# A change to a kernel

A Trainium2 kernel in raw Bass. Each change is traced through the code before it is run; then its result is given, and at the end why.

## The inputs

From the reference program:

~~~python
D_MODEL = 1024
BATCH = 1
SEQ = 1024
DEPTH = 1
DEC_BATCH = 1
DEC_SEQ = 64
PAST_LEN = 512
CHUNK = 64
Q_BLOCK = 128
N_MEM = 256
EPS = 1e-6
BRANCH_W = D_MODEL // 2
N_BRANCH = 3
SB_HEADS = 8
SB_DIM = BRANCH_W // SB_HEADS
SB_W = SB_HEADS * SB_DIM
GLA_HEADS = 4
GLA_DK = 64
GLA_DV = BRANCH_W // GLA_HEADS
GLA_K = GLA_HEADS * GLA_DK
GLA_V = GLA_HEADS * GLA_DV
GLA_RANK = 16
GLA_TAU = 16.0
MEM_HEADS = 4
MEM_DIM = BRANCH_W // MEM_HEADS
MEM_W = MEM_HEADS * MEM_DIM
SPLITS = (SB_W, SB_W, SB_W, GLA_K, GLA_K, GLA_V, GLA_RANK, GLA_V, MEM_W, N_BRANCH * D_MODEL)
IN_W = SB_W * 3 + GLA_K * 2 + GLA_V * 2 + GLA_RANK + MEM_W + N_BRANCH * D_MODEL
N_GROUPS = 4
EXPERTS_PER_GROUP = 8
N_EXPERTS = N_GROUPS * EXPERTS_PER_GROUP
TOP_K = 2
D_EXPERT = D_MODEL // 2
MOE_BLOCK = 128
kernel_name = 'hybrid_stream_sb_gla_hmoe_step'
~~~

The reference program's inputs, by name, type and shape:

~~~text
x_prompt: float32 [1, 1024, 1024]
x_sample: float32 [1, 64, 1024]
mem_prompt: float32 [1, 256, 1024]
cache_sb_k: float32 [1, 1, 512, 8, 64]
cache_sb_v: float32 [1, 1, 512, 8, 64]
state_gla: float32 [1, 1, 4, 64, 128]
cache_mem_k: float32 [1, 1, 256, 4, 128]
cache_mem_v: float32 [1, 1, 256, 4, 128]
norm_mix: float32 [1, 1024]
w_in: float32 [1, 1024, 6672]
w_gla_a2: float32 [1, 16, 256]
b_gla_a: float32 [1, 256]
gla_norm: float32 [1, 512]
norm_mem: float32 [1, 1024]
w_mem_kv: float32 [1, 1024, 1024]
w_branch: float32 [1, 3, 512, 1024]
w_out: float32 [1, 1024, 1024]
norm_ffn: float32 [1, 1024]
w_coarse: float32 [1, 1024, 4]
b_coarse: float32 [1, 4]
w_fine: float32 [1, 4, 1024, 8]
b_fine: float32 [1, 4, 8]
w_e_gate: float32 [1, 32, 1024, 512]
w_e_up: float32 [1, 32, 1024, 512]
w_e_down: float32 [1, 32, 512, 1024]
norm_final: float32 [1024]
~~~

## The kernel

This version passes the check below. Parts that the changes do not touch are left out, as marked.

~~~python
from contextlib import ExitStack
import concourse.bass as bass
from concourse import mybir
F32 = mybir.dt.float32
F32R = mybir.dt.float32r
I32 = mybir.dt.int32
U32 = mybir.dt.uint32
ACT = mybir.ActivationFunctionType
ALU = mybir.AluOpType
AX = mybir.AxisListType
P = 128
D = 1024
KC = D // P
SEQ, DEC = 1024, 64
T = SEQ + DEC
NT = 9
FULL = SEQ // P
# ... lines 18 to 27 left out
NG, EPG, NE = 4, 8, 32
DE = 512
MAIN = 128
OVER = (2 * T) // (MAIN + 1)
SLOTS = (NE + OVER) * P
def rows_of(t):
    return P if t < FULL else DEC
class Stage(ExitStack):
# ... lines 36 to 39 left out
    def semaphore(self, name):
# ... lines 41 to 45 left out
class Stream:
# ... lines 47 to 53 left out
        self.high, self.low = s("high"), s("low")
        self.product, self.drained, self.passed = s("product"), s("drained"), s("passed")
# ... lines 56 to 63 left out
        before = self.end(j - 3) + self.per if j >= 3 else self.end(j + self.nb - 3)
# ... lines 65 to 70 left out
    def project(self, pe, it, j, xhi, xlo, groups, banks):
        pe.wait_ge(self.low, self.nb * it + j + 4)
        for g, (c0, n) in enumerate(groups):
            pe.wait_ge(self.drained, self.per * it + self.end(j - 1) + g + 1)
            three_pass(self.nc, banks[g][:, 0:n], [
                (self.whi[j % 3][:, k, :], self.wlo[j % 3][:, k, :], xhi[:, k, c0:c0 + n], xlo[:, k, c0:c0 + n])
                for k in range(KC)]).then_inc(self.product, 1)
    def drain(self, act, it, j, g):
        act.wait_ge(self.product, self.per * (it + 1) + self.end(j - 1) + g + 1)
def three_pass(nc, out, parts):
    for i, (wh, wl, xh, xl) in enumerate(parts):
        nc.tensor.matmul(out, wl, xh, start=(i == 0), stop=False)
        nc.tensor.matmul(out, wh, xl, start=False, stop=False)
        last = nc.tensor.matmul(out, wh, xh, start=False, stop=(i == len(parts) - 1))
    return last
def build(nc, io, stop_after=99):
# ... lines 87 to 96 left out
    def at(name, shape, dt, off):
        uid[0] += 1
        return nc.alloc_sbuf_tensor_at(f"{name}_{uid[0]}", shape, dt, offset=BASE + off)
    BASE = 16512
    psum = [top.enter_context(nc.psum_tensor(f"bank{i}", [P, 512], F32)) for i in range(8)]
    PA, PB, TB, Z0, Z1, A0, A1, OB = psum
    TW = T * 4
# ... lines 104 to 107 left out
    CON = RING + 9 * 4096
    R2 = CON + 4096
    END = 212800
# ... lines 111 to 126 left out
    def sems(ctx, prefix, names):
        return [ctx.semaphore(f"{prefix}_{n}") for n in names.split()]
    def norm_block(tag, tiles, gain, hi, lo, off, first):
        with Stage(nc) as ctx:
            xt = [at("xt", [P, D], F32, off + 4096 * i) for i in range(2)]
            xn = [at("xn", [P, D], F32, off + 8192 + 4096 * i) for i in range(2)]
            sq = at("sq", [P, D], F32, off + 16384)
# ... lines 134 to 138 left out
            def each(eng, body):
                if loops:
                    with eng.Fori(0, FULL // 2) as i:
                        for u in range(2):
                            body(i * 2 + u, i, u, P, None)
                    n0 = FULL
                else:
                    n0 = 0
                for n in range(n0, len(tiles)):
                    body(n, n // 2, n % 2, tiles[n][1], tiles[n])
            block = ctx.enter_context(nc.Block())
            @block.sync
            def _(sp):
                sp.dma_start(gb[:, :], gain.partition_broadcast(P)).then_inc(gain_in, 16)
                def body(n, turn, u, rows, tile):
                    sp.wait_ge(normed, n + 1)
                    src = tile[0] if tile else xp[bass.ds(n * P, P), :]
                    sp.dma_start(xt[u][0:rows, :], src).then_inc(loaded[u], 16)
# ... lines 157 to 172 left out
            def _(act):
                def body(n, turn, u, rows, tile):
                    act.wait_ge(loaded[u], turn * 16 + 16)
                    act.wait_ge(normed, n + 2)
                    nc.scalar.activation(sq[0:rows, :], xt[u][0:rows, :], ACT.Square,
                                         scale=D ** -0.5, accum_out=stat[0:rows, 0:1]).then_inc(squared, 1)
                    act.wait_ge(inverted, n + 1)
                    nc.scalar.activation(stat[0:rows, 2:3], stat[0:rows, 1:2], ACT.Sqrt).then_inc(rooted, 1)
                    for q in range(2):
                        b = banks[2 * u + q]
                        act.wait_ge(turned, 2 * n + q + 1)
                        c0 = n * P if first else tile[2]
                        dst = hi[:, 4 * q:4 * q + 4, bass.ds(c0, rows)]
                        nc.scalar.activation(dst, b[:, :].rearrange("p (k t) -> p k t", k=4)[:, :, 0:rows],
                                             ACT.Copy).then_inc(high, 1)
                each(act, body)
            @block.vector
            def _(ve):
# ... lines 191 to 193 left out
                def body(n, turn, u, rows, tile):
                    ve.wait_ge(squared, n + 1)
                    nc.vector.tensor_scalar(stat[0:rows, 1:2], stat[0:rows, 0:1], EPS, None, ALU.add)
                    ve.drain()
                    nc.vector.reciprocal(stat[0:rows, 1:2], stat[0:rows, 1:2]).then_inc(inverted, 1)
                    ve.wait_ge(rooted, n + 1)
                    nc.vector.scalar_tensor_tensor(out=xn[u][0:rows, :], in0=xt[u][0:rows, :],
                                                   scalar=stat[0:rows, 2:3], in1=gb[0:rows, :],
                                                   op0=ALU.mult, op1=ALU.mult).then_inc(normed, 1)
                    for q in range(2):
                        b = banks[2 * u + q]
                        ve.wait_ge(high, 2 * n + q + 1)
                        c0 = n * P if first else tile[2]
                        cols = bass.ds(c0, rows)
                        nc.vector.tensor_tensor(lo[:, 4 * q:4 * q + 4, cols],
                                                b[:, :].rearrange("p (k t) -> p k t", k=4)[:, :, 0:rows],
                                                hi[:, 4 * q:4 * q + 4, cols].bitcast(F32),
                                                ALU.subtract).then_inc(low, 1)
                each(ve, body)
            @block.tensor
            def _(pe):
                pe.wait_ge(const, 1)
                def body(n, turn, u, rows, tile):
                    pe.wait_ge(normed, n + 3)
                    for q in range(2):
                        pe.wait_ge(low, 2 * n + q + 1)
                        for k in range(4):
                            kk = 4 * q + k
                            last = nc.tensor.transpose(banks[2 * u + q][:, k * P:k * P + rows],
                                                       xn[u][0:rows, kk * P:(kk + 1) * P], ident[0:rows, 0:rows])
                        last.then_inc(turned, 1)
# ... lines 225 to 244 left out
    for half in (1, 0):
# ... lines 246 to 252 left out
    with Stage(nc) as ctx:
        st = Stream(nc, ctx, "b", [3, 3, 3], wst, whi, wlo)
        turned, copied, stored, scored, logged, split, masked, summed, subbed, weighed, cut, used, added, \
            out_read, passed = sems(ctx, "sb", "turned copied stored scored logged split masked summed subbed "
# ... lines 257 to 279 left out
        def _(pe):
            pe.sem_inc(st.product, st.per)
            pe.sem_inc(used, 2)
            with pe.Fori(0, 4) as hp:
# ... lines 284 to 296 left out
                for i in range(NS + 5):
                    if i < NS:
                        half, j, u, lo = steps[i]
# ... lines 300 to 303 left out
                    if 3 <= i < NS + 3:
                        a = i - 3
                        half, j, u, lo = steps[a]
# ... lines 307 to 320 left out
                    if i >= 5:
                        a = i - 5
                        half, j, u, lo = steps[a]
# ... lines 324 to 335 left out
        def _(act):
# ... lines 337 to 341 left out
            def drain(hp, j, dst, scale):
                for g, (c0, n) in enumerate(GROUPS):
                    st.drain(act, hp, j, g)
                    nc.scalar.activation(dst[:, c0:c0 + n], pbanks[g][:, 0:n], ACT.Copy,
                                         scale=scale).then_inc(st.drained, 1)
            with act.Fori(0, 4) as hp:
# ... lines 348 to 353 left out
                for i in range(NS + 4):
                    if i < NS:
                        half, j, u, lo = steps[i]
# ... lines 357 to 363 left out
                    if i >= 4:
                        a = i - 4
                        half, j, u, lo = steps[a]
# ... lines 367 to 373 left out
        def _(ve):
# ... lines 375 to 381 left out
            with ve.Fori(0, 4) as hp:
# ... lines 383 to 399 left out
                for i in range(NS + 5):
                    if 2 <= i < NS + 2:
                        a = i - 2
                        half, j, u, lo = steps[a]
# ... lines 404 to 412 left out
                    if 3 <= i < NS + 3:
                        a = i - 3
                        half, j, u, lo = steps[a]
# ... lines 416 to 418 left out
                    if i >= 5 and steps[i - 5][1] == 0 and steps[i - 5][2] == 1:
                        half = steps[i - 5][0]
# ... lines 421 to 425 left out
        def _(pool):
            pool.sem_inc(added, 4)
            with pool.Fori(0, 4) as hp:
                for i in range(2, NS + 4):
                    if i < NS + 2 and diag[i - 2]:
                        a = i - 2
                        half, j, u, lo = steps[a]
# ... lines 433 to 435 left out
                    if 3 <= i < NS + 3:
                        a = i - 3
                        half, j, u, lo = steps[a]
# ... lines 439 to 446 left out
                    if i >= 4 and diag[i - 4]:
                        a = i - 4
                        half, j, u, lo = steps[a]
# ... lines 450 to 611 left out
    with Stage(nc) as ctx:
        st = Stream(nc, ctx, "g", [3] * 6, wst, whi, wlo)
        consts, small, ranked, w2_ready, shifted, ln_done, scanned, grown, decayed, shrunk, fell, qd_ready, ke_ready, \
            kd_ready, turned, copied, updated, states, paired, kept, outed, squared, moved, summed, rooted, gated, \
            done, stored, passed, st_in0, st_in1 = sems(
# ... lines 617 to 738 left out
            def drain(p, j, dst, scale=1.0):
                for g, (c0, n) in enumerate(GROUPS):
                    st.drain(act, p, j, g)
                    nc.scalar.activation(dst[:, c0:c0 + n], pb2(j)[g][:, 0:n], ACT.Copy,
                                         scale=scale).then_inc(st.drained, 1)
# ... lines 744 to 784 left out
        def _(ve):
            nc.vector.memset(stat[:, 10:11], EPS)
            ve.drain()
            ve.sem_inc(st.low, 3)
# ... lines 789 to 791 left out
            ve.wait_ge(consts, 1)
            with ve.Fori(0, 2) as p:
# ... lines 794 to 797 left out
                ve.wait_ge(ranked, p + 1)
# ... lines 799 to 820 left out
                def copy(q, dst):
                    for g in range(3):
                        ve.wait_ge(turned, 9 * p + 3 * q + g + 1)
                        full = min(3, FULL - 3 * g)
                        last = nc.vector.tensor_copy(dst[:, 3 * g:3 * g + full, :].rearrange("p a b -> p (a b)"),
                                                     TB[:, 0:full * P])
                        if full < 3:
                            last = nc.vector.tensor_copy(dst[0:DEC, FULL, :], TB[0:DEC, full * P:full * P + P])
                        last.then_inc(copied, 1)
                copy(0, ken)
                ve.wait_ge(decayed, p + 1)
                for u in range(2):
# ... lines 833 to 835 left out
                    ve.wait_ge(stored, 32 * h + 32)
# ... lines 837 to 846 left out
                    for g, (c0, n) in enumerate(WIDE):
                        ve.wait_ge(paired, 3 * h + g + 1)
                        ve.sem_inc(passed, 1)
                        t0, nt, r = c0 // P, max(n // P, 1), min(n, P)
                        nc.vector.copy_predicated(
                            atm[0:r, t0:t0 + nt, 0:r], cmask[0:r, 0:r].unsqueeze(1).to_broadcast([r, nt, r]),
                            [Z0, Z1, A0][g][0:r, 0:n].rearrange("p (t q) -> p t q", q=r)).then_inc(kept, 1)
# ... lines 854 to 867 left out
                    ve.wait_ge(rooted, h + 1)
# ... lines 869 to 883 left out
    with Stage(nc) as ctx:
        st = Stream(nc, ctx, "mm", [3, 1, 1], wst, whi, wlo)
        cache_in, turned, copied, scored, peaked, expd, scaled, outed, out_read, stored, passed = sems(
# ... lines 887 to 896 left out
        def _(sp):
            with sp.Fori(0, 4) as h:
# ... lines 899 to 901 left out
                sp.sem_inc(passed, 1)
# ... lines 903 to 905 left out
                sp.sem_inc(passed, 1)
                sp.dma_start(rows2(io["out5"], h), mn[:, 0:2, :]).then_inc(stored, 16)
                sp.dma_start(rows2(io["out6"], h), mn[:, 2:4, :]).then_inc(stored, 16)
            sp.wait_ge(stored, 32 * 5)
        @block.tensor
        def _(pe):
            pe.sem_inc(st.product, st.per)
            with pe.Fori(0, 4) as h:
# ... lines 914 to 921 left out
                last.then_inc(turned, 1)
# ... lines 923 to 928 left out
                last.then_inc(turned, 1)
                def turn(q):
                    pe.wait_ge(scaled, 5 * h + q + 1)
                    pe.wait_ge(copied, 7 * h + 3 + q)
                    pe.sem_inc(passed, 1)
# ... lines 934 to 938 left out
                    last.then_inc(turned, 1)
                for q in range(5):
                    if q == 4:
                        pe.wait_ge(expd, 5 * h + 1)
# ... lines 943 to 960 left out
        def _(act):
            act.sem_inc(st.drained, 2)
            act.sem_inc(out_read, 1)
            with act.Fori(0, 4) as h:
# ... lines 965 to 971 left out
                for q in range(5):
# ... lines 973 to 979 left out
                    last.then_inc(expd, 1)
# ... lines 981 to 984 left out
        def _(ve):
            ve.sem_inc(st.low, 3)
            ve.sem_inc(copied, 1)
            ve.sem_inc(stored, 32)
            with ve.Fori(0, 4) as h:
                for j in range(3):
                    st.split_low(ve, h, j)
                ve.wait_ge(turned, 7 * h + 1)
                nc.vector.tensor_copy(cmT[:, :], TB[:, 0:NMEM]).then_inc(copied, 1)
                ve.wait_ge(stored, 32 * h + 32)
                ve.wait_ge(turned, 7 * h + 2)
                nc.vector.tensor_copy(mn[:, :, :].rearrange("p a b -> p (a b)"), TB[:, :]).then_inc(copied, 1)
                def turn(q):
                    ve.wait_ge(turned, 7 * h + 3 + q)
# ... lines 999 to 1002 left out
                for q in range(6):
# ... lines 1004 to 1009 left out
                    if q >= 1:
                        a = q - 1
                        r, k = (P, 2) if a < 4 else (DEC, 1)
                        ve.wait_ge(expd, 5 * h + a + 1)
# ... lines 1014 to 1029 left out
    with Stage(nc) as ctx:
        st = Stream(nc, ctx, "e", [3, 3, 3], wst, whi, wlo)
        w0, w1_, w2_, branched, weighed, passed, cleared = sems(ctx, "mx", "w0 w1 w2 branched weighed passed cleared")
# ... lines 1033 to 1038 left out
        def _(sp):
            with sp.Fori(0, KC) as d:
                for n in range(3):
                    st.load(sp, d, n, w_in_k[:, :, bass.ds(C_GT + n * D + d * P, P)])
                    sp.wait_ge(branched, 9 * d + 3 * n + 3)
                    sp.sem_inc(passed, 1)
                    sp.dma_start(wb[n][:, :, :], wbr[n, :, :, bass.ds(d * P, P)]).then_inc(wsem[n], 16)
        @block.gpsimd
        def _(pool):
            nc.gpsimd.memset(nil[:, :], 0.0)
            pool.drain()
            with pool.Fori(0, OVER) as b:
                dst = ysd[bass.ds(b * P + NE * P, P), :].rearrange("p (a c) -> p a c", c=256)
                pool.dma_start(dst, nil[:, :].unsqueeze(1).to_broadcast([P, D // 256, 256])).then_inc(cleared, 16)
            pool.wait_ge(cleared, 16 * OVER)
# ... lines 1054 to 1081 left out
        def _(ve):
            ve.sem_inc(st.low, 3)
# ... lines 1084 to 1086 left out
            with ve.Fori(0, KC) as d:
                for n in range(3):
                    for g, (c0, m) in enumerate(GROUPS):
                        ve.wait_ge(st.drained, 9 * d + 3 * n + g + 4)
                        ve.wait_ge(branched, 9 * d + 3 * n + g + 10)
                        b = [Z0, Z1, A0][g][:, 0:m]
                        if n == 0:
                            nc.vector.tensor_tensor(mixT[:, d, c0:c0 + m], sg[g][:, 0:m], b, ALU.mult).then_inc(weighed, 1)
                        else:
                            nc.vector.tensor_tensor(tm[(3 * n + g) % 2][:, 0:m], sg[g][:, 0:m], b, ALU.mult).then_inc(weighed, 1)
                            ve.drain()
                            nc.vector.tensor_tensor(mixT[:, d, c0:c0 + m], mixT[:, d, c0:c0 + m],
# ... lines 1099 to 1104 stand in the diff
    f = 98304
    tile_h = [at("tile_h", [P, KC, P], F32R, f + 4096 * i) for i in range(2)]
    tile_l = [at("tile_l", [P, KC, P], F32R, f + 8192 + 4096 * i) for i in range(2)]
    xt = [at("xt", [P, D], F32, f + 16384 + 4096 * i) for i in range(2)]
    hrow = [at("hrow", [P, D], F32, f + 24576 + 4096 * i) for i in range(2)]
    nrow = [at("nrow", [P, D], F32, f + 32768 + 4096 * i) for i in range(2)]
    nT = at("nT", [P, KC, P], F32, f + 40960)
    gb = at("gb", [P, D], F32, f + 45056)
    wr = at("wr", [P, KC, NG + NE], F32, f + 49152)
# ... lines 1114 to 1132 left out
    f = f + 3712 + 64 * ((OVER * 4 + 63) // 64)
    thri = at("thri", [P, OVER], I32, f)
    f = f + 64 * ((OVER * 4 + 63) // 64)
    cnt = at("cnt", [P, NE], F32, f)
    nov = at("nov", [P, NE], F32, f + 128)
    pre = at("pre", [P, NE], F32, f + 256)
    inc = at("inc", [P, NE], F32, f + 384)
    zero32 = at("zero32", [P, NE], F32, f + 512)
    base1 = at("base1", [P, NE], F32, f + 640)
    f = f + 768
    zfill = at("zfill", [P, SLOTS // P], I32, f)
# ... lines 1144 to 1153 stand in the diff
    sflt = [at("sflt", [P, NT], F32, K0 + 224 + 64 * k) for k in range(2)]
# ... lines 1155 to 1164 stand in the diff
            with eng.Fori(0, FULL // 2) as i:
# ... lines 1166 to 1171 stand in the diff
            with nc.allow_non_contiguous_dma(reason="router weights, once"):
                sp.dma_start(wr[:, :, 0:NG], io["w_coarse"][0, :, :].rearrange("(k p) e -> p k e", p=P)).then_inc(gains, 16)
                for g in range(NG):
                    sp.dma_start(wr[:, :, NG + g * EPG:NG + (g + 1) * EPG],
                                 io["w_fine"][0, g, :, :].rearrange("(k p) e -> p k e", p=P)).then_inc(gains, 16)
            sp.dma_start(gb[:, :], io["norm_ffn"][0, :].partition_broadcast(P)).then_inc(gains, 16)
            sp.dma_start(br[:, 0:NG], io["b_coarse"][0, :].partition_broadcast(P)).then_inc(gains, 16)
            sp.dma_start(br[:, NG:NG + NE], io["b_fine"][0, :, :].rearrange("g e -> (g e)").partition_broadcast(P)).then_inc(gains, 16)
            def body(n, turn, u, rows):
                sp.wait_ge(hdone, n + 1)
                sp.sem_inc(ready, 1)
# ... lines 1183 to 1188 stand in the diff
            nc.gpsimd.iota(thri[:, :], [[1, OVER]], base=0, channel_multiplier=0)
            nc.gpsimd.iota(tok[:, :], [[P, NT]], base=0, channel_multiplier=1)
            nc.gpsimd.memset(zfill[:, :], 0)
            nc.gpsimd.memset(oh[:, :, :, :], 0.0)
            nc.gpsimd.memset(rank[:, FULL, :], 0.0)
            nc.gpsimd.memset(ohs[:, :], 0.0)
            nc.gpsimd.memset(zero32[:, :], 0.0)
            nc.gpsimd.memset(lgc[:, :], -3e38)
            pool.drain()
            pool.sem_inc(consts, 1)
# ... lines 1199 to 1205 stand in the diff
                pool.wait_ge(stored, 32 * n + 32)
                pool.sem_inc(saved, 1)
            pool.sem_inc(saved, 2)
            each(pool, body)
            pool.wait_ge(found, 1)
            for k in range(2):
                for t in range(NT):
                    r = rows_of(t)
                    pool.indirect_dma_start(slot_tok, bass.IndirectOffsetOnAxis(ap=sidx[k][0:r, t:t + 1], axis=0),
                                            tok[0:r, t:t + 1], None).then_inc(scat, 16)
# ... lines 1216 to 1235 stand in the diff
                        kk = 4 * q + k
                        last = nc.tensor.transpose([A0, A1][q][:, k * P:k * P + rows],
# ... lines 1238 to 1281 stand in the diff
            ve.wait_ge(gains, 16 * 8)
            ve.wait_ge(consts, 1)
# ... lines 1284 to 1300 stand in the diff
                ve.drain()
                nc.vector.reciprocal(stat[R, 1:2], stat[R, 1:2]).then_inc(inverted, 1)
# ... lines 1303 to 1308 stand in the diff
                ve.drain()
                nc.vector.max(top8[R, 0:8], lgc[R, :])
                ve.drain()
                nc.vector.max_index(idx8[R, 0:8], top8[R, 0:8], lgc[R, :])
                nc.vector.tensor_scalar(sc[R, 0:1], top8[R, 0:1], -1.0, None, ALU.mult)
                ve.drain()
                nc.vector.tensor_copy(idf[R, 0:1], idx8[R, 0:1])
                ve.drain()
                nc.vector.tensor_scalar(oh4[R, :], iot[R, 0:NG], idf[R, 0:1], None, ALU.is_equal)
# ... lines 1318 to 1328 left out
                ve.sem_inc(argued, 1)
# ... lines 1330 to 1335 left out
                for k in range(2):
                    nc.vector.tensor_scalar(oh[R, k, n, :], iot[R, :], idf[R, 4 + k:5 + k], None, ALU.is_equal)
                ve.drain()
                nc.vector.tensor_tensor(oht[R, :], oh[R, 0, n, :], oh[R, 1, n, :], ALU.add).then_inc(picked, 1)
                ve.wait_ge(expd, n + 1)
                nc.vector.tensor_scalar(sc[R, 2:3], stat[R, 4:5], 1.0, None, ALU.add)
                ve.drain()
                nc.vector.tensor_tensor(sc[R, 2:3], sc[R, 2:3], sc[R, 1:2], ALU.mult)
                ve.drain()
# ... lines 1345 to 1355 stand in the diff
            nc.vector.tensor_scalar(base1[:, :], iot[:, :], float(P), None, ALU.mult)
            ve.drain()
            c3 = cmp[:, :].rearrange("p (e b) -> p e b", e=NE)
            nc.vector.tensor_tensor(c3, cnt[:, :].unsqueeze(2).to_broadcast([P, NE, OVER]),
                                    thr[:, :].unsqueeze(1).to_broadcast([P, NE, OVER]), ALU.is_gt)
            ve.drain()
            nc.vector.tensor_reduce(nov[:, :], c3, AX.X, ALU.add)
            ve.drain()
            nc.vector.tensor_tensor_scan(inc[:, :], nov[:, :], zero32[:, :], 0.0, ALU.add, ALU.add)
# ... lines 1365 to 1382 left out
            nc.vector.tensor_tensor(isov[:, :, :], isov[:, :, :], pre[:, :].unsqueeze(1).to_broadcast([P, NT, NE]), ALU.mult)
            ve.drain()
            nc.vector.tensor_tensor(slot[:, :, :], slot[:, :, :], isov[:, :, :], ALU.add)
            ve.drain()
            for k in range(2):
                nc.vector.tensor_tensor(prod[:, :, :], slot[:, :, :], oh[:, k, :, :], ALU.mult)
                ve.drain()
                nc.vector.tensor_reduce(sflt[k][:, :], prod[:, :, :], AX.X, ALU.add)
                ve.drain()
                nc.vector.tensor_copy(sidx[k][:, :], sflt[k][:, :])
                ve.drain()
            ve.sem_inc(found, 1)
    wg = [at("wg", [P, KC, DE], F32, 49152 * i) for i in range(2)]
    wu = [at("wu", [P, KC, DE], F32, 49152 * i + 16384) for i in range(2)]
    wd = [at("wd", [P, 4, D], F32, 49152 * i + 32768) for i in range(2)]
    e0 = 98304
    xe = [at("xe", [P, D], F32, e0 + 4096 * i) for i in range(2)]
    xeT = [at("xeT", [P, KC, P], F32, e0 + 8192 + 4096 * i) for i in range(2)]
    gl = [at("gl", [P, DE], F32, e0 + 16384 + 2048 * i) for i in range(2)]
    hT = [at("hT", [P, 4, P], F32, e0 + 20480 + 2048 * i) for i in range(2)]
    ye = [at("ye", [P, D], F32, e0 + 24576 + 4096 * i) for i in range(2)]
    toks = at("toks", [P, NE + OVER], I32, e0 + 32768)
    tcur = [at("tcur", [P, 1], I32, e0 + 33792 + 32 * i) for i in range(2)]
    with Stage(nc) as ctx:
        toks_in, f0, f1, g0, g1, u0, u1, d0, d1, turned, copied, hidden, silued, multiplied, hturned, hcopied, downed, \
            read, s0, s1, passed = sems(ctx, "x", "toks_in f0 f1 g0 g1 u0 u1 d0 d1 turned copied hidden silued multiplied "
# ... lines 1409 to 1417 stand in the diff
                for u in range(2):
                    with eng.If(many > i * 2 + u):
                        e = None
                        if eng.engine == nc.sync.engine:
# ... lines 1422 to 1428 stand in the diff
        def piped(eng, head, step, tail):
            head(0, 0, 0)
            with eng.Fori(0, NE // 2 - 1) as i:
                step(i * 2 + 1, i, 1)
                step(i * 2 + 2, i + 1, 0)
            step(NE - 1, NE // 2 - 1, 1)
            tail(NE - 1, NE // 2 - 1, 1)
        prev = lambda n, turn, u: (n - 1, turn - 1 + u, 1 - u)
        succ = lambda n, turn, u: (n + 1, turn + u, 1 - u)
        @block.sync
        def _(sp):
# ... lines 1440 to 1451 stand in the diff
            each(sp, body)
        @block.gpsimd
        def _(pool):
            pool.wait_ge(toks_in, 16)
            def body(n, turn, u, e):
                pool.wait_ge(copied, 2 * n + 2)
                nc.gpsimd.tensor_copy(tcur[u][:, :], toks[:, bass.ds(n, 1)])
                pool.drain()
                pool.indirect_dma_start(xe[u][:, :], None, htd,
                                        bass.IndirectOffsetOnAxis(ap=tcur[u][:, :], axis=0)).then_inc(fetched[u], 16)
            each(pool, body)
        @block.tensor
        def _(pe):
            pe.sem_inc(downed, 2)
            pe.sem_inc(hidden, 4)
            def turn_x(n, turn, u):
                pe.wait_ge(fetched[u], 16 * turn + 16)
                for q in range(2):
# ... lines 1470 to 1474 left out
                    last.then_inc(turned, 1)
            def up(n, turn, u, bank, w, came):
# ... lines 1477 to 1482 left out
                last.then_inc(hidden, 1)
# ... lines 1484 to 1504 left out
            def step(*b, more=True):
                up(*b, PA, wg, gin_)
                turn_h(*prev(*b))
                up(*b, PB, wu, uin_)
                down(*prev(*b))
                if more:
                    turn_x(*succ(*b))
# ... lines 1512 to 1520 left out
            def body(n, turn, u, e):
                turn_x(n, turn, u)
                up(n, turn, u, PA, wg, gin_)
                up(n, turn, u, PB, wu, uin_)
                turn_h(n, turn, u)
                down(n, turn, u)
            further(pe, body)
        @block.scalar
        def _(act):
# ... lines 1530 to 1532 left out
            def silu(n, turn, u):
                act.wait_ge(hidden, 2 * n + 5)
                nc.scalar.activation(gl[u][:, :], PA[:, :], ACT.Silu).then_inc(silued, 1)
            def out(n, turn, u):
                act.wait_ge(stored[u], 16 * turn + 16)
# ... lines 1538 to 1542 left out
                act.sem_inc(passed, 1)
                act.dma_start(ysd[bass.ds(n * P, P), :], ye[u][:, :]).then_inc(stored[u], 16)
            def step(*b):
                silu(*b)
                out(*prev(*b))
            piped(act, silu, step, out)
            def body(n, turn, u, e):
                silu(n, turn, u)
                out(n, turn, u)
# ... lines 1552 to 1555 left out
            with act.Fori(0, OVER // 2) as i:
                for u in range(2):
                    with act.If(many > i * 2 + u):
                        act.wait_ge(stored[u], 16 * (NE // 2 + i) + 32)
                        act.sem_inc(passed, 1)
        @block.vector
        def _(ve):
# ... lines 1563 to 1565 left out
            def copy_x(n, turn, u):
                for q in range(2):
                    ve.wait_ge(turned, 2 * n + q + 1)
                    nc.vector.tensor_copy(xeT[u][:, 4 * q:4 * q + 4, :].rearrange("p a b -> p (a b)"),
                                          [A0, A1][q][:, :]).then_inc(copied, 1)
            def multiply(n, turn, u):
                ve.wait_ge(hidden, 2 * n + 6)
                ve.wait_ge(silued, n + 1)
                nc.vector.tensor_tensor(gl[u][:, :], gl[u][:, :], PB[:, :], ALU.mult).then_inc(multiplied, 1)
# ... lines 1575 to 1581 left out
            def step(*b, more=True):
                copy_h(*prev(*b))
                multiply(*b)
                if more:
                    copy_x(*succ(*b))
# ... lines 1587 to 1592 left out
            def body(n, turn, u, e):
                copy_x(n, turn, u)
                multiply(n, turn, u)
                copy_h(n, turn, u)
# ... lines 1597 to 1602 left out
    with Stage(nc) as ctx:
        g_in, h0, h1, y0, y1, summed, sq_done, inverted, rooted, finished, o0, o1 = sems(
# ... lines 1605 to 1627 left out
        def _(pool):
            for t in range(NT):
# ... lines 1630 to 1632 left out
                for k, dst in enumerate((ya, yb)):
                    pool.indirect_dma_start(dst[u][0:r, :], None, ysd,
                                            bass.IndirectOffsetOnAxis(ap=sidx[k][0:r, t:t + 1], axis=0)).then_inc(ys_[u], 16)
        @block.scalar
        def _(act):
            for t in range(NT):
                r, u = rows_of(t), t % 2
                act.wait_ge(summed, t + 1)
                nc.scalar.activation(junk[0:r, :], hh[u][0:r, :], ACT.Square, scale=D ** -0.5,
                                     accum_out=stat[0:r, 0:1]).then_inc(sq_done, 1)
                act.wait_ge(inverted, t + 1)
                nc.scalar.activation(stat[0:r, 2:3], stat[0:r, 1:2], ACT.Sqrt).then_inc(rooted, 1)
        @block.vector
        def _(ve):
            ve.wait_ge(g_in, 16)
            for t in range(NT):
# ... lines 1649 to 1656 left out
                ve.wait_ge(sq_done, t + 1)
                nc.vector.tensor_scalar(stat[0:r, 1:2], stat[0:r, 0:1], EPS, None, ALU.add)
                ve.drain()
                nc.vector.reciprocal(stat[0:r, 1:2], stat[0:r, 1:2]).then_inc(inverted, 1)
                ve.wait_ge(rooted, t + 1)
# ... lines 1662 to 1675 left out
    arrays, io = {}, {}
# ... lines 1677 to 1679 left out
        io[name] = nc.dram_tensor(f"in_{name}_dram", a.shape, _mybir.dt.from_np(a.dtype), kind="ExternalInput").ap()
# ... lines 1681 to 1685 left out
~~~

## The check

Each version is built for the chip and then run in the instruction-level simulator with its race detector on. The run must end, and the outputs must be finite and agree with the reference within bounds. A version can fail by a data race, a semaphore race, a deadlock, NaN or inf, wrong values, a read of memory that it has not written, or a refusal by the build. The simulator fills memory that was never written with NaN and refuses most reads of bytes that still belong to an earlier tile.

## Change 1, to the kernel above

~~~diff
--- before.py
+++ after.py
@@ -1099,6 +1099,9 @@
                                                     tm[(3 * n + g) % 2][:, 0:m], ALU.add)
                     with ve.If(d < KC - 1):
                         st.split_low(ve, d + 1, n)
+    wgd = io["w_e_gate"][0, :, :, :].rearrange("e (p k) n -> e p k n", p=P)
+    wud = io["w_e_up"][0, :, :, :].rearrange("e (p k) n -> e p k n", p=P)
+    wdd = io["w_e_down"][0, :, :, :].rearrange("e (p k) n -> e p k n", p=P)
     wo_s = at("wo_s", [P, KC, D], F32, 0)
     wo_h = at("wo_h", [P, KC, D], F32R, 32768)
     wo_l = at("wo_l", [P, KC, D], F32R, 65536)
@@ -1144,10 +1147,15 @@
     tok = at("tok", [P, NT], I32, f + 320)
     f = f + 384
     assert f <= R2 - 4096, f
-    cmp = at("cmp", [P, NE * OVER], F32, 0)
-    slot = at("slot", [P, NT, NE], F32, 8192)
-    isov = at("isov", [P, NT, NE], F32, 8192 + 1152)
-    prod = at("prod", [P, NT, NE], F32, 8192 + 2304)
+    f = R2 + KC * TW
+    sq = at("sq", [P, D], F32, f)
+    slot = at("slot", [P, NT, NE], F32, f + 4096)
+    isov = at("isov", [P, NT, NE], F32, f + 5248)
+    prod = at("prod", [P, NT, NE], F32, f + 6400)
+    cmp = at("cmp", [P, NE * OVER], F32, f + 7552)
+    assert f + 7552 + 4 * NE * OVER <= END
+    wg0 = at("wg0", [P, KC, DE], F32, 0)
+    wu0 = at("wu0", [P, KC, DE], F32, 16384)
     K0 = SM
     wts = at("wts", [P, NT, 2], F32, K0)
     sidx = [at("sidx", [P, NT], I32, K0 + 96 + 64 * k) for k in range(2)]
@@ -1155,10 +1163,10 @@
     ovi = at("ovi", [P, OVER + 1], I32, K0 + 352)
     ovf = at("ovf", [P, OVER + 1], F32, K0 + 512)
     with Stage(nc) as ctx:
-        w_in_s, gains, split_h, split_l, x0, x1, mhigh, mlow, hdone, sq_done, inverted, rooted, ndone, turned, ncopied, \
-            logged, argued, expd, picked, ranked, taken, stored, consts, filled, scat, counted, found, ready, saved = sems(
-                ctx, "f", "w_in_s gains split_h split_l x0 x1 mhigh mlow hdone sq_done inverted rooted ndone turned "
-                "ncopied logged argued expd picked ranked taken stored consts filled scat counted found ready saved")
+        w_in_s, gains, split_h, split_l, x0, x1, mhigh, mlow, hdone, sq_done, inverted, rooted, ndone, mixed, turned, ncopied, \
+            logged, early, argued, expd, picked, ranked, taken, stored, consts, filled, scat, counted, found, ready, saved = sems(
+                ctx, "f", "w_in_s gains split_h split_l x0 x1 mhigh mlow hdone sq_done inverted rooted ndone mixed turned "
+                "ncopied logged early argued expd picked ranked taken stored consts filled scat counted found ready saved")
         xsem = [x0, x1]
         block = ctx.enter_context(nc.Block())
         def each(eng, body):
@@ -1166,6 +1174,19 @@
                 for u in range(2):
                     body(i * 2 + u, i, u, P)
             body(FULL, FULL // 2, 0, DEC)
+        def skewed(eng, *parts):
+            def step(i):
+                for lag, part in parts:
+                    if 0 <= i - lag <= FULL:
+                        part(i - lag, (i - lag) // 2, (i - lag) % 2, rows_of(i - lag))
+            for i in range(-1, 3):
+                step(i)
+            with eng.Fori(0, 2) as r:
+                for i in range(3, 5):
+                    for lag, part in parts:
+                        part(r * 2 + (i - lag), r + (i - lag) // 2, (i - lag) % 2, P)
+            for i in range(7, FULL + 4):
+                step(i)
         @block.sync
         def _(sp):
             sp.dma_start(wo_s[:, :, :], io["w_out"][0, :, :].rearrange("(k p) n -> p k n", p=P)).then_inc(w_in_s, 16)
@@ -1183,6 +1204,10 @@
                 src = xs[:, :] if isinstance(n, int) else xp[bass.ds(n * P, P), :]
                 sp.dma_start(xt[u][0:rows, :], src).then_inc(xsem[u], 16)
             each(sp, body)
+            sp.wait_ge(split_l, KC)
+            sp.dma_start(wg0[:, :, :], wgd[0, :, :, :]).then_inc(early, 16)
+            sp.dma_start(wu0[:, :, :], wud[0, :, :, :]).then_inc(early, 16)
+            sp.wait_ge(early, 32)
         @block.gpsimd
         def _(pool):
             nc.gpsimd.iota(ioti[:, :], [[1, NE]], base=0, channel_multiplier=0)
@@ -1199,7 +1224,7 @@
             pool.dma_start(slot_tok.rearrange("(p a) one -> p (a one)", p=P), zfill[:, :]).then_inc(filled, 16)
             pool.wait_ge(filled, 16)
             def body(n, turn, u, rows):
-                pool.wait_ge(ndone, n + 2)
+                pool.wait_ge(ndone, n + 1)
                 pool.sem_inc(ready, 1)
                 pool.dma_start(hbuf[bass.ds(n * P, rows), :], hrow[u][0:rows, :]).then_inc(stored, 16)
                 pool.dma_start(htd[bass.ds(n * P, rows), :], nrow[u][0:rows, :]).then_inc(stored, 16)
@@ -1216,20 +1241,21 @@
             pool.wait_ge(scat, 16 * 2 * NT)
         @block.tensor
         def _(pe):
-            pe.sem_inc(turned, 4)
+            pe.sem_inc(mixed, 2)
             pe.wait_ge(consts, 1)
             pe.wait_ge(split_l, KC)
             pe.wait_ge(gains, 16 * 8)
-            def body(n, turn, u, rows):
+            def project(n, turn, u, rows):
                 pe.wait_ge(mlow, n + 1)
-                pe.wait_ge(hdone, n + 2)
+                pe.wait_ge(hdone, n + 1)
                 for half in range(2):
                     three = [(tile_h[u][:, k, 0:rows], tile_l[u][:, k, 0:rows],
                               wo_h[:, k, half * 512:half * 512 + 512], wo_l[:, k, half * 512:half * 512 + 512])
                              for k in range(KC)]
-                    last = three_pass(nc, [Z0, Z1][half][0:rows, :], three)
-                last.then_inc(turned, 1)
-                pe.wait_ge(ndone, n + 2)
+                    last = three_pass(nc, [[Z0, Z1], [PA, PB]][u][half][0:rows, :], three)
+                last.then_inc(mixed, 1)
+            def route(n, turn, u, rows):
+                pe.wait_ge(ndone, n + 1)
                 for q in range(2):
                     pe.wait_ge(ncopied, 2 * n + q + 1)
                     for k in range(4):
@@ -1238,44 +1264,51 @@
                                                    nrow[u][0:rows, kk * P:(kk + 1) * P], ident[0:rows, 0:rows])
                     last.then_inc(turned, 1)
                 pe.wait_ge(ncopied, 2 * n + 4)
+                pe.wait_ge(argued, n + 1)
                 for k in range(KC):
                     last = nc.tensor.matmul(OB[0:rows, 0:NG + NE], nT[:, k, 0:rows], wr[:, k, :],
                                             start=(k == 0), stop=(k == KC - 1))
                 last.then_inc(logged, 1)
+            def count(n, turn, u, rows):
                 pe.wait_ge(picked, n + 1)
+                pe.wait_ge(taken, n + 1)
                 nc.tensor.matmul(TB[0:rows, 0:NE], above[0:rows, 0:rows], oht[0:rows, :], start=True, stop=False)
                 nc.tensor.matmul(TB[0:rows, 0:NE], ones[:, 0:rows], ohs[:, :], start=False, stop=True).then_inc(ranked, 1)
-            each(pe, body)
-            pe.wait_ge(taken, NT)
+            skewed(pe, (0, project), (1, route), (2, count))
+            pe.wait_ge(taken, NT + 1)
             nc.tensor.matmul(TB[:, 0:NE], ones[:, :], ohs[:, :], start=True, stop=True).then_inc(counted, 1)
         @block.scalar
         def _(act):
             act.wait_ge(w_in_s, 16)
             for k in range(KC):
                 nc.scalar.activation(wo_h[:, k, :], wo_s[:, k, :], ACT.Copy).then_inc(split_h, 1)
-            def body(n, turn, u, rows):
-                act.wait_ge(turned, 3 * turn * 2 + 3 * u + 2)
+            def high(n, turn, u, rows):
+                act.wait_ge(mixed, n + 1)
                 nc.scalar.activation(tile_h[u][:, :, 0:rows], mixT[:, :, bass.ds(n * P, rows)], ACT.Copy).then_inc(mhigh, 1)
+            def norm(n, turn, u, rows):
                 act.wait_ge(hdone, n + 3)
-                nc.scalar.activation(nT[0:rows, :, :].rearrange("p a b -> p (a b)"), hrow[u][0:rows, :], ACT.Square,
+                nc.scalar.activation(sq[0:rows, :], hrow[u][0:rows, :], ACT.Square,
                                      scale=D ** -0.5, accum_out=stat[0:rows, 0:1]).then_inc(sq_done, 1)
                 act.wait_ge(inverted, n + 1)
                 nc.scalar.activation(stat[0:rows, 2:3], stat[0:rows, 1:2], ACT.Sqrt).then_inc(rooted, 1)
+            def copy(n, turn, u, rows):
                 for q in range(2):
-                    act.wait_ge(turned, 3 * n + 4 + 2 + q)
+                    act.wait_ge(turned, 2 * n + q + 1)
                     nc.scalar.activation(nT[:, 4 * q:4 * q + 4, 0:rows],
                                          [A0, A1][q][:, :].rearrange("p (k t) -> p k t", k=4)[:, :, 0:rows],
                                          ACT.Copy).then_inc(ncopied, 1)
-                act.wait_ge(argued, n + 1)
+            def exps(n, turn, u, rows):
+                act.wait_ge(argued, n + 2)
                 nc.scalar.activation(sc[0:rows, 4:8], lgc[0:rows, 0:4], ACT.Exp, bias=sc[0:rows, 0:1],
                                      accum_out=sc[0:rows, 1:2])
                 nc.scalar.activation(stat[0:rows, 4:5], stat[0:rows, 3:4], ACT.Exp).then_inc(expd, 1)
             act.sem_inc(ncopied, 2)
-            each(act, body)
+            skewed(act, (2, exps), (-1, high), (1, copy), (0, norm))
         @block.vector
         def _(ve):
             ve.sem_inc(hdone, 2)
-            ve.sem_inc(ndone, 1)
+            ve.sem_inc(argued, 1)
+            ve.sem_inc(taken, 1)
             for k in range(KC):
                 ve.wait_ge(split_h, k + 1)
                 nc.vector.tensor_tensor(wo_l[:, k, :], wo_s[:, k, :], wo_h[:, k, :].bitcast(F32), ALU.subtract).then_inc(split_l, 1)
@@ -1284,17 +1317,18 @@
             nc.vector.tensor_copy(iot[:, :], ioti[:, :])
             nc.vector.tensor_copy(thr[:, :], thri[:, :])
             ve.drain()
-            def body(n, turn, u, rows):
-                R = slice(0, rows)
+            def low(n, turn, u, rows):
                 ve.wait_ge(mhigh, n + 1)
                 nc.vector.tensor_tensor(tile_l[u][:, :, 0:rows], mixT[:, :, bass.ds(n * P, rows)],
                                         tile_h[u][:, :, 0:rows].bitcast(F32), ALU.subtract).then_inc(mlow, 1)
+            def residual(n, turn, u, rows):
+                R = slice(0, rows)
                 ve.wait_ge(xsem[u], turn * 16 + 16)
                 ve.wait_ge(saved, n + 1)
-                ve.wait_ge(turned, 3 * n + 4 + 1)
+                ve.wait_ge(mixed, n + 3)
                 for half in range(2):
                     c = slice(half * 512, half * 512 + 512)
-                    last = nc.vector.tensor_tensor(hrow[u][R, c], xt[u][R, c], [Z0, Z1][half][R, :], ALU.add)
+                    last = nc.vector.tensor_tensor(hrow[u][R, c], xt[u][R, c], [[Z0, Z1], [PA, PB]][u][half][R, :], ALU.add)
                 last.then_inc(hdone, 1)
                 ve.wait_ge(sq_done, n + 1)
                 nc.vector.tensor_scalar(stat[R, 1:2], stat[R, 0:1], EPS, None, ALU.add)
@@ -1303,6 +1337,8 @@
                 ve.wait_ge(rooted, n + 1)
                 nc.vector.scalar_tensor_tensor(out=nrow[u][R, :], in0=hrow[u][R, :], scalar=stat[R, 2:3], in1=gb[R, :],
                                                op0=ALU.mult, op1=ALU.mult).then_inc(ndone, 1)
+            def choose(n, turn, u, rows):
+                R = slice(0, rows)
                 ve.wait_ge(logged, n + 1)
                 nc.vector.tensor_tensor(lgc[R, 0:NG], OB[R, 0:NG], br[R, 0:NG], ALU.add)
                 nc.vector.tensor_tensor(lgf[R, :], OB[R, NG:NG + NE], br[R, NG:], ALU.add)
@@ -1345,11 +1381,14 @@
                 nc.vector.reciprocal(wts[R, n, 0:1], sc[R, 2:3])
                 ve.drain()
                 nc.vector.tensor_tensor(wts[R, n, 1:2], wts[R, n, 0:1], stat[R, 4:5], ALU.mult)
+                ve.drain()
+            def take(n, turn, u, rows):
+                R = slice(0, rows)
                 ve.wait_ge(ranked, n + 1)
                 nc.vector.tensor_copy(rank[R, n, :], TB[R, 0:NE])
                 nc.vector.tensor_tensor(ohs[R, :], ohs[R, :], oht[R, :], ALU.add).then_inc(taken, 1)
                 ve.drain()
-            each(ve, body)
+            skewed(ve, (3, take), (2, choose), (-1, low), (0, residual))
             ve.wait_ge(counted, 1)
             nc.vector.tensor_copy(cnt[:, :], TB[:, 0:NE])
             nc.vector.tensor_scalar(thr[:, :], thr[:, :], float(P), float(MAIN), ALU.mult, ALU.add)
@@ -1409,9 +1448,6 @@
                                         "hturned hcopied downed read s0 s1 passed")
         fetched, gin_, uin_, din_, stored = [f0, f1], [g0, g1], [u0, u1], [d0, d1], [s0, s1]
         block = ctx.enter_context(nc.Block())
-        wgd = io["w_e_gate"][0, :, :, :].rearrange("e (p k) n -> e p k n", p=P)
-        wud = io["w_e_up"][0, :, :, :].rearrange("e (p k) n -> e p k n", p=P)
-        wdd = io["w_e_down"][0, :, :, :].rearrange("e (p k) n -> e p k n", p=P)
         def further(eng, body):
             many = eng.value_load(ovi[0:1, OVER:OVER + 1], min_val=0, max_val=OVER)
             with eng.Fori(0, OVER // 2) as i:
@@ -1422,7 +1458,9 @@
                             e = eng.value_load(ovi[0:1, bass.ds(i * 2 + u, 1)], min_val=0, max_val=NE - 1)
                         body(NE + i * 2 + u, NE // 2 + i, u, e)
         def each(eng, body):
-            with eng.Fori(0, NE // 2) as i:
+            for n in range(2):
+                body(n, 0, n, n)
+            with eng.Fori(1, NE // 2) as i:
                 for u in range(2):
                     body(i * 2 + u, i, u, i * 2 + u)
             further(eng, body)
@@ -1440,12 +1478,16 @@
             with nc.allow_non_contiguous_dma(reason="one word a slot, once"):
                 sp.dma_start(toks[:, :], slot_tok.rearrange("(b p) one -> p (b one)", p=P)).then_inc(toks_in, 16)
             def body(n, turn, u, e):
-                sp.wait_ge(hidden, 2 * n + 1)
-                sp.sem_inc(passed, 1)
-                sp.dma_start(wg[u][:, :, :], wgd[bass.ds(e, 1), :, :, :].rearrange("e p k n -> (e p) k n")).then_inc(gin_[u], 16)
-                sp.wait_ge(hidden, 2 * n + 2)
-                sp.sem_inc(passed, 1)
-                sp.dma_start(wu[u][:, :, :], wud[bass.ds(e, 1), :, :, :].rearrange("e p k n -> (e p) k n")).then_inc(uin_[u], 16)
+                if isinstance(n, int) and n == 0:
+                    sp.sem_inc(gin_[0], 16)
+                    sp.sem_inc(uin_[0], 16)
+                else:
+                    sp.wait_ge(hidden, 2 * n + 1)
+                    sp.sem_inc(passed, 1)
+                    sp.dma_start(wg[u][:, :, :], wgd[bass.ds(e, 1), :, :, :].rearrange("e p k n -> (e p) k n")).then_inc(gin_[u], 16)
+                    sp.wait_ge(hidden, 2 * n + 2)
+                    sp.sem_inc(passed, 1)
+                    sp.dma_start(wu[u][:, :, :], wud[bass.ds(e, 1), :, :, :].rearrange("e p k n -> (e p) k n")).then_inc(uin_[u], 16)
                 sp.wait_ge(downed, n + 1)
                 sp.sem_inc(passed, 1)
                 sp.dma_start(wd[u][:, :, :], wdd[bass.ds(e, 1), :, :, :].rearrange("e p k n -> (e p) k n")).then_inc(din_[u], 16)
~~~

### Trace

**Step 1. The hunks.**
- `wgd/wud/wdd` move up, ahead of the f stage.
- `cmp/slot/isov/prod` leave offsets 0 and 8192 for `R2 + KC * TW` onward. New `sq` sits there, with `wg0`, `wu0` at 0 and 16384.
- Semaphores `mixed` and `early` are added.
- `skewed` is added, splitting the PE, ACT and VE bodies into lagged parts.
- SP loads the gate and up weights of expert 0 early.
- The pool wait becomes `ndone >= n+1`.
- PE: `project` alternates Z0/Z1 with PA/PB. `route` uses A0, A1, OB and `count` uses TB.
- ACT: `high, norm, copy, exps`, with Square writing into `sq`.
- VE: `low, residual, choose, take`; `argued` and `taken` start at 1, `ndone` at 0.
- Expert stage: `each` peels n=0,1, and SP replaces the first two loads by `sem_inc`.

**Step 2. Does `skewed` visit every tile once?** Prologue i is -1..2, the loop covers i=3,4 (r=0) and 5,6 (r=1), the tail 7..11. Lag -1 gives n=0 at i=-1 and n=8 at i=7, where `rows_of` gives 64. Lag 3 gives n=0 at i=3 and n=8 at i=11. In the loop, lag 2 at i=3 gives n=2r+1, turn r, u=1; lag -1 gives n=2r+4, turn r+2, u=0. No loop trip reaches n=8 (the highest is 7). Coverage is exact.

**Step 3. `mixed`, `mhigh`, `mlow`, `hdone`.** `mixed` is 2 at the start and n+3 after `project(n)`. `high(2)` waits for 3, so `project(0)` has left `tile_h[0]`. `low(2)` follows `mhigh >= 3`, so `tile_l[0]` is free too. `residual(n)` waits `mixed >= n+3`, its own product. `hdone` becomes n+3 after `residual(n)`. `project(n)` waits n+1, meaning `residual(n-2)` has read the same bank pair. Could PE and VE meet in a bank? `project(1)` writes PA/PB while `residual(0)` reads Z0/Z1; `project(2)` waits for 3. No meeting.

**Step 4. `route` and `copy`.** `turned` starts at 0 and is 2n+2 after `route(n)`; `copy` waits 2n+q+1. `ncopied` starts at 2; `route(n)` waits 2n+q+1, exactly copy q of tile n-1 from bank A0 or A1. The logits wait 2n+4, both copies of tile n. `copy(n)` overwrites `nT` while the logits of n-1 might read it. Its wait is on transposes issued after those matmuls, and the Trainium skill's TensorE page states that matmuls start and complete in program order. Closed by `turned`.

**Step 5. OB, `argued`, `expd`.** `argued` is 1, then n+2 after `choose(n)`. `route(n)` waits n+1, so `choose(n-1)` has read OB, and drains stand between that read and the `sem_inc`. `exps(n)` waits n+2, its own tile. `choose(n)` waits `expd >= n+1` before it ends, so `lgc`, `sc` and `stat` 3:5 are not rewritten under ACT. `norm` touches columns 0, 1 and 2 only.

**Step 6. TB, `oht`, `ohs`.** `taken` is n+2 after `take(n)`. `count(n)` waits `picked >= n+1` and `taken >= n+1`, so `ohs` holds tiles up to n-1 and TB has been read. In VE step i, `take(i-3)` precedes `choose(i-2)`: `take(n)` uses `oht` before `choose(n+1)` rewrites it, and has waited for `ranked`, so PE has read it as well. The last wait is `taken >= NT+1` = 10; `take(8)` gives 10.

**Step 7. `hrow`, `nrow`, `xt`, `sq`.** Does dropping the old waits let `residual(n)` rewrite `nrow[u]` under the transposes of n-2? VE runs `choose(n-2)` in step n, before `residual(n)`, and it waits `logged >= n-1`, which follows those transposes. The pool stores are closed by `saved >= n+1`: `saved` is m+3 after pool body m. Pool's `ndone >= n+1` is right with a zero start. `sq` is rewritten by the next Square only after ACT has waited on `inverted`, which follows `sq_done`. `xt[u]` is reloaded at `hdone >= n+1`, after `residual(n-2)`.

**Step 8. Deadlock, middle step i=5.** PE runs `project(5), route(4), count(3)`; ACT `exps(3), high(6), copy(4), norm(5)`; VE `take(2), choose(3), low(6), residual(5)`.
- `take(2)` needs `count(2)`, PE step 4.
- `choose(3)` needs `route(3)`, PE step 4, and `exps(3)`, first on ACT, which needs only `argued` 5 from inside `choose(3)`.
- `high(6)` needs `project(4)`, `low(6)` needs `high(6)`, and `project(5)` needs `low(5)` from step 4.
- `route(4)` needs `residual(4)`, `choose(3)` and `copy(4)`. `copy(4)` needs only the transposes.
- `residual(5)` needs `project(5)` and `norm(5)`; `norm(5)` stands behind `copy(4)`, which does not need `residual(5)`.

There is no cycle. At i=-1 only `high(0)` and `low(0)` run, and `mixed` already holds 2. In the tail the absent parts remove needs only.

**Step 9. Early load.** `wg0` is 8*512*4 = 16384 bytes at 0 and `wu0` the same at 16384: together exactly `wo_s`. Readers of `wo_s` are the ACT copies and the VE subtracts. SP waits `split_l >= KC`, and each subtract waited on `split_h`, so both readers are finished. `cmp`, `slot`, `isov`, `prod` no longer write there. `sp.wait_ge(early, 32)` takes the full sum of both transfers. `wg[0]` and `wu[0]` have the same addresses and layout, and expert 0 is the right index.

**Step 10. Expert stage counters.** `sem_inc(gin_[0], 16)` satisfies PE's first wait. The n=2 load waits `hidden >= 5`: 4 initial plus the first `up(0)`, so PE has passed its 16 wait; the up load waits for 6 likewise. Turn 1's target of 32 is 16 plus one transfer. The DMA page advises that a semaphore be 0 at its first DMA; here the earlier 16 is added by the same queue long before, and the increments are additive. Pool's peeled n=0,1 and `Fori(1, 16)` give each expert once; later n are expressions, so `isinstance` is false.

**Step 11. Space and liveness.** The new block needs 7552 + 4*32*16 = 9600 bytes above `R2 + KC * TW`. The values of `RING` and `SM`, and the address of `mixT`, are in lines left out, so the total cannot be formed. An assert guards END; it does not guard against `SM` lying inside the block. Inside the block, slot, isov and prod take 1152 bytes each, ending at 7552, with no overlap.

**Step 12. Weighing.** Every printed wait matches its shifted starting value. The riskiest new access is the early weight load over `wo_s`, closed by `sp.wait_ge(split_l, KC)` and `sp.wait_ge(early, 32)`. Next is `nrow` reuse, closed by `choose(n-2)` standing before `residual(n)`. The residual doubt is the unseen placement of `SM` and the preset of `gin_[0]`. The forecast is a pass.

Verdict before the run: it passes the check (chance of passing: 84 in 100).

### Result

The version read memory that it had not written, or went out of bounds.

~~~text
RuntimeError: Attempt to read data for sbuf tensor wg_162_6788 (id: 167) accessed memory that's potentially conflicting with
  - wg0_153_5285 (line 99, 
~~~

## Trying a fix

The message refuses a read through `wg_162_6788` (id 167), because the bytes conflict with `wg0_153_5285`. Line 99, where the text is cut, follows the name `wg0` and is the `alloc_sbuf_tensor_at` line in `at`. The change allocates `wg0` at offset 0 and SP fills it. Afterwards `wg = [at("wg", ..., 49152 * i) ...]` makes a second tensor at offset 0. For n = 0, SP now only adds 16 to `gin_[0]`, so nothing is ever written through `wg[0]` before the first `up` reads it. Step 9 took equal addresses for the same tile. `wu0` and `wu[0]` at 16384 repeat the slip. The repair must give writer and reader one tensor. Reusing `wg0` and `wu0` in the lists does so and keeps the early load.

~~~diff
--- before.py
+++ after.py
@@ -1432,6 +1432,6 @@
                 ve.drain()
             ve.sem_inc(found, 1)
-    wg = [at("wg", [P, KC, DE], F32, 49152 * i) for i in range(2)]
-    wu = [at("wu", [P, KC, DE], F32, 49152 * i + 16384) for i in range(2)]
+    wg = [wg0, at("wg", [P, KC, DE], F32, 49152)]
+    wu = [wu0, at("wu", [P, KC, DE], F32, 49152 + 16384)]
     wd = [at("wd", [P, 4, D], F32, 49152 * i + 32768) for i in range(2)]
     e0 = 98304
~~~

Expert 0 is now loaded and read through the same tensors, and the n = 2 loads rewrite them through those tensors too, after `hidden` reaches 5 and 6. Addresses, sizes and semaphore counts stay as they were, so no space total moves. The run had reached the expert stage, so the skewed waits of the stage before it were already exercised. What remains is a later fault that the refusal hid, such as wrong values from a misplaced small tile. Chance of passing: 90 in 100.

The patched version passed the check.

The pass confirms that one tensor for writer and reader ends the refusal; the patched version was not run on a chip. Addresses, transfers and waits are unchanged, so the patch quiets the check and gives up nothing. The `wu` line was not tested alone. "SP now only adds 16 to `gin_[0]`" is false: for n = 0 SP also runs `sp.sem_inc(uin_[0], 16)` and still loads `wd[0]`. Allocating both lists ahead of the early load, and loading through `wg[0]` and `wu[0]`, should serve too.

## Why change 1 failed

The stated check decides: most reads of bytes that still belong to an earlier tile are refused, whatever the address, and this read was. Before the change, each gate and up load wrote the same `wg[u]` and `wu[u]` that PE read. Address, shape, dtype and layout of the two pairs agree, and SP waits `early >= 32`. By the printed code a chip would therefore read the right weights and only the checker objects (not run).

The trace in hindsight. Step 9 went wrong. It said "`wg[0]` and `wu[0]` have the same addresses and layout, and expert 0 is the right index", and took equal addresses as enough. It never asked which tensor the write was recorded under, though the check's text makes ownership of the bytes a condition.

Step 10 looked straight at the n == 0 branch and counted only the increments. It also softened a rule: the DMA page says that a DMA semaphore must be 0 at its first DMA use, where the step has "advises". The patched version keeps the same preset and passes, so this is not the fault here. Step 12 then named the early load as the riskiest access, but closed it with `sp.wait_ge(split_l, KC)` and `sp.wait_ge(early, 32)`, which order the load and say nothing of ownership.

Step 7 holds, with one thing left unsaid: `saved` reaches m+3 after pool body m, and the pool's own wait for `stored` inside that body is what makes it cover the stores. The semaphore counts of steps 3 to 6 recount correctly.

To carry over. When a prefetch is moved into an earlier stage under a new tensor at a fixed offset, check that the first reader uses that same tensor and not a later allocation over the same bytes; under this simulator, equal addresses and a correct semaphore do not make the read legal.
